# A change to a kernel

A Trainium2 kernel in Tile. Each change is traced through the code before it is run; then its result is given, and at the end why.

## The inputs

From the reference program:

~~~python
D_MODEL = 1024
BATCH = 1
SEQ = 1024
DEPTH = 2
SB_HEADS = 8
SB_HEAD_DIM = 64
SB_WIDTH = SB_HEADS * SB_HEAD_DIM
RET_HEADS = 4
RET_HEAD_DIM = 128
RET_WIDTH = RET_HEADS * RET_HEAD_DIM
EVEN_IN = 3 * SB_WIDTH + 4 * RET_WIDTH
GLA_HEADS = 4
GLA_DK = 128
GLA_DV = 256
GLA_K_WIDTH = GLA_HEADS * GLA_DK
GLA_V_WIDTH = GLA_HEADS * GLA_DV
GLA_GATE_RANK = 16
GLA_GATE_TAU = 16.0
ODD_IN = 2 * GLA_K_WIDTH + 2 * GLA_V_WIDTH + GLA_GATE_RANK
D_FF = 2816
CONV_WIDTH = 3
Q_BLOCK = 128
RET_CHUNK = 128
GLA_CHUNK = 64
ROPE_BASE = 10000.0
EPS = 1e-6
N_EVEN = (DEPTH + 1) // 2
N_ODD = DEPTH // 2
kernel_name = "hybrid_stickbreak_retention_gla_convffn"
_drawn_inputs = setup_inputs
def setup_inputs(seed: int = 0) -> dict:
    key = jax.random.key(seed)
    ks = jax.random.split(key, 20)
    f32 = jnp.float32
    def nrm(k, shape, scale):
        return jax.random.normal(k, shape, f32) * scale
    return {
        'x': nrm(ks[0], (BATCH, SEQ, D_MODEL), 1.0),
        'mix_norm_g': 1.0 + nrm(ks[1], (DEPTH, D_MODEL), 0.02),
        'even_w_in': nrm(ks[2], (N_EVEN, D_MODEL, EVEN_IN), D_MODEL ** -0.5),
        'sb_q_gain': 1.0 + nrm(ks[3], (N_EVEN, SB_HEAD_DIM), 0.02),
        'sb_k_gain': 1.0 + nrm(ks[4], (N_EVEN, SB_HEAD_DIM), 0.02),
        'ret_out_gain': 1.0 + nrm(ks[5], (N_EVEN, RET_HEAD_DIM), 0.02),
        'even_w_out': nrm(ks[6], (N_EVEN, SB_WIDTH + RET_WIDTH, D_MODEL), (SB_WIDTH + RET_WIDTH) ** -0.5),
        'odd_w_in': nrm(ks[7], (N_ODD, D_MODEL, ODD_IN), D_MODEL ** -0.5),
        'gla_w_alpha': nrm(ks[8], (N_ODD, GLA_GATE_RANK, GLA_K_WIDTH), GLA_GATE_RANK ** -0.5),
        'gla_b_alpha': nrm(ks[9], (N_ODD, GLA_K_WIDTH), 0.1),
        'gla_out_gain': 1.0 + nrm(ks[10], (N_ODD, GLA_DV), 0.02),
        'odd_w_out': nrm(ks[11], (N_ODD, GLA_V_WIDTH, D_MODEL), GLA_V_WIDTH ** -0.5),
        'ffn_norm_g': 1.0 + nrm(ks[12], (DEPTH, D_MODEL), 0.02),
        'ffn_w_up': nrm(ks[13], (DEPTH, D_MODEL, 2 * D_FF), D_MODEL ** -0.5),
        'ffn_conv_w': nrm(ks[14], (DEPTH, CONV_WIDTH, D_FF), CONV_WIDTH ** -0.5),
        'ffn_conv_b': nrm(ks[15], (DEPTH, D_FF), 0.01),
        'ffn_w_down': nrm(ks[16], (DEPTH, D_FF, D_MODEL), D_FF ** -0.5),
    }
def setup_inputs(seed=0):
    import zlib
    import numpy as np
    out = dict(_drawn_inputs(seed))
    spreads = {}
    factors = {'sb_q_gain': 8.0,
     'sb_k_gain': 8.0,
     'ret_out_gain': 4.598,
     'gla_b_alpha': 2.909,
     'gla_out_gain': 6.198,
     'ffn_norm_g': 2.784,
     'ffn_conv_b': 7.837}
    for name, (base, spread) in spreads.items():
        noise = np.random.default_rng([zlib.crc32(name.encode()), seed]).standard_normal(out[name].shape)
        drawn = base * np.exp(spread * noise) if base else spread * noise
        out[name] = __import__('jax').numpy.asarray(drawn.astype(out[name].dtype))
    for name, factor in factors.items():
        out[name] = (out[name] * factor).astype(out[name].dtype)
    return out
~~~

## The kernel

This version passes the check below. Parts that the changes do not touch are left out, as marked.

~~~python
import contextlib
import functools
import itertools
import numpy as np
import concourse.bass as bass
import concourse.tile as tile
from concourse import mybir
F32 = mybir.dt.float32
F32R = mybir.dt.float32r
BF16 = mybir.dt.bfloat16
AF = mybir.ActivationFunctionType
ALU = mybir.AluOpType
PSUM = bass.MemoryType.PSUM
P = 128
T = 1024
D = 1024
NC = 8
NF = 22
EPS = 1e-6
HALVES = (slice(0, 512), slice(512, 1024))
# ... lines 21 to 33 left out
class Trunk:
# ... lines 35 to 39 left out
    def pj(self, name, tag="pj"):
# ... lines 41 to 50 left out
    def load_weight(self, src, cols=D):
        parts = []
        for o in range(0, cols, 512):
            n = min(512, cols - o)
            raw = self.wp.tile([P, 512], F32, tag="wr", name="wr", bufs=6)[:, :n]
            self.nc.sync.dma_start(raw, src[:, o:o + n])
            parts.append(raw)
        return parts
    def operand(self, x, engine=None):
        nc = self.nc
        n = x.shape[1]
        hi = self.wp.tile([P, 512], F32R, tag="wh", name="wh", bufs=6)[:, :n]
        self.last_hi = nc.scalar.copy(hi, x).ins
        lo = self.wp.tile([P, 512], F32R, tag="wl", name="wl", bufs=6)[:, :n]
        self.last_lo = (engine or nc.gpsimd).tensor_tensor(lo, x, hi.bitcast(F32), op=ALU.subtract).ins
        return hi, lo
    def split_weight(self, src, cols=D):
        return [self.operand(raw) for raw in self.load_weight(src, cols)]
    def unit(self, ps, ops, half, c, m=P, last=NC - 1):
# ... lines 70 to 72 left out
        hi, lo = ops[c // per]
# ... lines 74 to 77 left out
    def begin(self, gen):
        if gen is not None:
            wait = next(gen, None)
            if wait is not None:
                self.pending.append([wait, gen])
# ... lines 83 to 92 left out
    def split_parts(self, srcs, ops):
        for raw in [r for src in srcs for r in self.load_weight(src)]:
            ops.append(self.operand(raw, self.split_engine))
            yield
    def work(self, units, then=None):
        for (srcs, body), after in zip(units, [u[0] for u in units[1:]] + [then]):
# ... lines 99 to 107 left out
            for i, _ in enumerate(body(ops)):
# ... lines 109 to 118 left out
    def project(self, src, evac, tag="pj"):
        def body(ops):
            for half in range(2):
                ps = self.pj("pj", tag)
                for c in range(NC):
                    self.unit(ps, ops, half, c)
                    if c == NC - 1:
                        self.begin(evac(half, ps))
                    yield
        return [src], body
    def unit_tok(self, o, ws, tb, c, start):
        nc = self.nc
        hi, lo = ws[c // 2]
        w = slice((c % 2) * 256, (c % 2 + 1) * 256)
        t = slice(tb * P, (tb + 1) * P)
# ... lines 134 to 136 left out
    def project_tok(self, srcs, evac, tags=()):
        def body(ws):
            for tp in range(4):
                ps = self.pj("pv", tags[tp] if tp < len(tags) else "pj")
                for k in range(2):
                    for c in range(NC):
                        self.unit_tok(ps[:, k * 256:(k + 1) * 256], ws, 2 * tp + k, c, c == 0)
                        if k == 1 and c == NC - 1:
                            self.begin(evac(tp, ps))
                        if c % 2:
                            yield
        return srcs, body
    def project_tok_chunks(self, ws, evac):
        pss = [self.psum.tile([P, 512], F32, tag=t, name="pv", bufs=2) for t in ("pj", "pj", "z", "z")]
        for c in range(NC):
            for tb in range(NC):
                self.unit_tok(pss[tb // 2][:, tb % 2 * 256:(tb % 2 + 1) * 256], ws, tb, c, c == 0 and tb % 2 == 0)
        for tp, ps in enumerate(pss):
            self.begin(evac(tp, ps))
    def mean(self, name, x, hi, lo):
        nc = self.nc
        nc.scalar.copy(hi, x)
        nc.vector.tensor_tensor(lo, x, hi.bitcast(F32), op=ALU.subtract)
        ps = self.stat(name)
        nc.tensor.matmul(ps, self.ones_r, hi, start=True, stop=False)
        nc.tensor.matmul(ps, self.ones_r, lo, start=False, stop=True)
        return ps
    def rsqrt(self, out, mean, tmp, k=1.0):
        nc = self.nc
        nc.scalar.activation(out, mean, AF.Ln, scale=k, bias=self.eps)
        self.last_exp = nc.scalar.activation(out, out, AF.Exp, scale=-0.5).ins
        nc.vector.scalar_tensor_tensor(tmp, mean, EPS / k, out, op0=ALU.add, op1=ALU.mult)
        nc.vector.scalar_tensor_tensor(tmp, tmp, -0.5 * k, out, op0=ALU.mult, op1=ALU.mult)
        nc.vector.scalar_tensor_tensor(out, tmp, 1.5, out, op0=ALU.add, op1=ALU.mult)
    def norm_begin(self, pool, bufs=1, tags=("ssum0", "ssum1", "nsq")):
        self.np_, self.nbufs, self.ntag, self.ntmp = pool, bufs, tags[2], None
        self.ssum = [pool.tile([P, 512], F32, tag=t, name="ssum", bufs=bufs if tags[0] == tags[1] else 1)
                     for t in tags[:2]]
        self.first_sq = [True, True]
    def square_sum(self, h, on_pool=False, add_on_pool=False, halves=(0, 1)):
        nc = self.nc
        add = (nc.gpsimd if add_on_pool else nc.vector).tensor_tensor
        for i in halves:
            s, ssum = HALVES[i], self.ssum[i]
            if self.first_sq[i]:
                nc.scalar.activation(ssum, h[:, s], AF.Square)
                self.first_sq[i] = False
                continue
            if self.ntmp is None:
                sq = self.np_.tile([P, 512], F32, tag=self.ntag, name="nsq", bufs=self.nbufs)
# ... lines 187 to 193 left out
            add(ssum, ssum, sq, op=ALU.add)
    def norm_chunk(self, c, h, gi):
# ... lines 196 to 199 left out
        hi, lo = [self.xs.tile([P, T], F32R, tag="xs", name=n, bufs=16) for n in ("xhi", "xlo")]
        for s in HALVES if c == 0 else (slice(0, T),):
            nc.scalar.activation(hi[:, s], h[:, s], AF.Copy, scale=g)
            nc.vector.scalar_tensor_tensor(lo[:, s], h[:, s], g, hi[:, s].bitcast(F32), op0=ALU.mult, op1=ALU.subtract)
        self.xhi.append(hi)
        self.xlo.append(lo)
    def norm_half(self, c, h, gi, half):
# ... lines 207 to 211 left out
        nc.scalar.activation(self.xhi[c][:, s], h[:, s], AF.Copy, scale=g)
        nc.vector.scalar_tensor_tensor(self.xlo[c][:, s], h[:, s], g, self.xhi[c][:, s].bitcast(F32),
                                       op0=ALU.mult, op1=ALU.subtract)
        self.square_sum(h, add_on_pool=True, halves=(half,))
    def norm_end(self, tok):
        nc = self.nc
        self.rstd = self.cp.tile([P, T], F32, tag="rstd", name="rstd", bufs=1)
        for s, ssum, tag in zip(HALVES, self.ssum, ("st", "O")):
            ps = self.stat("pn", tag)
            nc.tensor.matmul(ps, self.ones_d, ssum, start=True, stop=True)
            tmp = self.np_.tile([P, 512], F32, tag=self.ntag, name="ntmp", bufs=self.nbufs)
            self.rsqrt(self.rstd[:, s], ps, tmp)
        if tok:
            ps = self.stat("pt")
            for tb in range(NC):
                nc.tensor.matmul(ps[:, tb:tb + 1], self.ssum[tb // 4][:, tb % 4 * P:(tb % 4 + 1) * P],
                                 self.ones_d[:, 0:1], start=True, stop=True)
            self.rstd_tok = self.cp.tile([P, NC], F32, tag="rstdt", name="rstdt", bufs=1)
            tmp = self.np_.tile([P, NC], F32, tag="ntmpt", name="ntmpt", bufs=1)
            self.rsqrt(self.rstd_tok, ps[:, :NC], tmp)
    def out_left(self, wsrc, d, get, engine, early):
        nc = self.nc
        raw = {}
        def load(k):
            unit, o = {"11": (d, 0), "12": (d, 512), "21": (d + 4, 0), "22": (d + 4, 512)}[k]
            raw[k] = get(k) if k in ("21", "22") else self.wp.tile([P, 512], F32, tag="wr", name="wr", bufs=6)
            nc.sync.dma_start(raw[k], wsrc[unit][:, o:o + 512])
        def operand(k):
            return self.operand(raw[k], engine)
        def add(o, a, b, op=ALU.subtract):
            nc.gpsimd.tensor_tensor(raw[o], raw[a], raw[b], op=op)
        def sums():
            load("21")
            load("22")
            raw["s2"] = get("s2")
# ... lines 247 to 268 left out
    def out_lefts(self, wsrc, ds, n, engine=None, early=False):
        def get(i):
            def f(k):
                if i == 0 and k != "s2" and engine is None and not early:
                    return self.wp.tile([P, 512], F32, tag="wr", name="wr", bufs=6)
                return self.lg.tile([P, 512], F32, tag="glo" if k == "22" or (i == 0 and k == "21") else "ghi",
                                    name="wr", bufs=3)
            return f
        ops = [self.out_left(wsrc, d, get(i), engine, early) for i, d in enumerate(ds)]
# ... lines 278 to 282 left out
    def out_sum(self, cat, k, c, engine):
# ... lines 284 to 290 left out
        engine.tensor_tensor(o, a, b, op=ALU.subtract)
    def out_hi(self, cat, k, c):
# ... lines 293 to 296 left out
        return self.nc.scalar.copy(self.right[c][k][0], b).ins
    def out_lo(self, cat, k, c, engine):
        i, j = c, c + 4
        b = cat[i if k in (1, 5, 7) else j][:, HALVES[k in (3, 5, 6)]]
        hi, lo = self.right[c][k]
        return engine.tensor_tensor(lo, b, hi.bitcast(F32), op=ALU.subtract).ins
# ... lines 303 to 312 left out
    def out_first(self, cat, res, norm, mm, gate):
# ... lines 314 to 317 left out
        self.slot = {(c, k): o + c for k, o in ((7, 0), (5, 4), (4, 8), (1, 12), (2, 16), (3, 20), (6, 24))
                     for c in range(4)}
# ... lines 320 to 326 left out
        group = self.out_group((0, 1), self.lefts, self.h, res, True)
        H = functools.partial(self.out_hi, cat)
        L = functools.partial(self.out_lo, cat)
        with tc.manual_schedule(engines=self.MANUAL):
            for c in range(4):
                sm(5, c, g)
            next(norm)
            next(norm)
# ... lines 335 to 338 left out
            next(norm)
            for c in range(4):
                L(1, c, g if c == 3 else v)
            for _ in norm:
# ... lines 343 to 346 left out
            next(group)
# ... lines 348 to 365 left out
        return group
    def out_group(self, ds, ops, h, res, part, cs=range(4)):
# ... lines 368 to 370 left out
        begin = {}
# ... lines 372 to 386 left out
        def sums(block, bank, end):
            for p, d in enumerate(ds):
                d, s = d + (4 if block[0] == "2" else 0), HALVES[block[1] == "2"]
                if (block, p) not in begin:
                    begin[block, p] = h[d][:, s] if not part else \
                        self.rr.tile([P, 512], F32, tag="rr", name="rr", bufs=8)
                    nc.sync.dma_start(begin[block, p], res[d][:, s])
                x = begin[block, p]
# ... lines 395 to 417 left out
    def sb_qk(self, pool, begin=None):
# ... lines 419 to 422 left out
        def split(st, s, ts, key):
# ... lines 424 to 427 left out
            for hd in range(2):
# ... lines 429 to 431 left out
                nc.vector.scalar_tensor_tensor(low, st[own], gain[own], t.bitcast(F32), op0=ALU.mult, op1=ALU.subtract)
# ... lines 433 to 435 left out
        def evac(tp, ps):
            if begin and tp > 1:
                e = [begin() for _ in range(2)]
            else:
                e = [pool.tile([P, 512], F32, tag=t, name=t, bufs=2) for t in ("e0", "e1")]
            es[tp] = e[0]
            rt = self.rstd_tok[:, 2 * tp:2 * tp + 2]
            for j in range(2):
                js = slice(j * 256, (j + 1) * 256)
                nc.scalar.activation(e[1][:, js], ps[:, js], AF.Square, scale=rt[:, j:j + 1])
            r = pool.tile([P, 8], F32, tag="r8", name="r8", bufs=4)
            nc.vector.tensor_reduce(r, e[1].rearrange("p (a b) -> p a b", b=64), axis=mybir.AxisListType.X, op=ALU.add)
            rt = rt.unsqueeze(2).broadcast_to([P, 2, 4])
            if begin:
                nc.vector.tensor_scalar(r, r, 1.0 / 64, None, op0=ALU.mult)
                m, r = r, pool.tile([P, 8], F32, tag="r9", name="r9", bufs=4)
                self.rsqrt(r, m, m)
                nc.vector.tensor_tensor(r.rearrange("p (a b) -> p a b", b=4), r.rearrange("p (a b) -> p a b", b=4), rt, op=ALU.mult)
                yield 1
            else:
                nc.vector.tensor_scalar(r, r, 1.0 / 64, EPS, op0=ALU.mult, op1=ALU.add)
                nc.gpsimd.tensor_tensor(r, r, self.mhalf.broadcast_to([P, 8]), op=ALU.pow)
                r3 = r.rearrange("p (a b) -> p a b", b=4)
                nc.gpsimd.tensor_tensor(r3, r3, rt, op=ALU.mult)
                yield W1
            nc.vector.tensor_tensor(e[0].rearrange("p (a b) -> p a b", b=64), ps.rearrange("p (a b) -> p a b", b=64),
                                    r.unsqueeze(2).broadcast_to([P, 8, 64]), op=ALU.mult)
            if tp % 2 == 0:
                return
            s = HALVES[tp // 2]
            yield W2
            for i, ts in enumerate((q, k)):
                st = self.stat("st")
                for j in range(4):
                    o = j % 2 * 256 + i * P
                    nc.tensor.transpose(st[:, j * P:(j + 1) * P], es[tp - 1 + j // 2][:, o:o + P], self.ident)
                split(st, s, ts, i)
                yield W3
        return q, k, evac
    def sb_attend(self, q, k, v, vc, cat, pool):
# ... lines 476 to 502 left out
        def back(w, qb, hd, b, e, end):
            n = e - b
            tp = self.psum.tile([P, 512], F32, tag="T", name="T", bufs=2)
            for j in range(n // P):
                js = slice(j * P, (j + 1) * P)
                nc.tensor.transpose(tp[:, js], w[:, js], self.ident)
            wt = pool.tile([P, 512], F32, tag="wt", name="wt", bufs=2)
            (nc.vector.tensor_copy if hd else nc.scalar.copy)(wt[:, :n], tp[:, :n])
# ... lines 511 to 536 left out
    def ret_rope(self, src, pool):
        nc = self.nc
        rot = self.lp.tile([P, T], F32, tag="L", name="rot", bufs=10)
        def evac(half, ps):
            s = HALVES[half]
            t = pool.tile([P, 512], F32, tag="e0", name="e0", bufs=2)
            u = pool.tile([P, 512], F32, tag="e1", name="e1", bufs=2)
            nc.vector.tensor_tensor(t, ps, self.cos[:, s], op=ALU.mult)
            nc.vector.tensor_tensor(u[0:64], ps[64:128], self.sin[64:128, s], op=ALU.mult)
            nc.vector.tensor_tensor(u[64:128], ps[0:64], self.sin[0:64, s], op=ALU.mult)
            nc.gpsimd.tensor_tensor(rot[:, s], t, u, op=ALU.add)
        return rot, self.project(src, evac)
    def ret_attend(self, h, q, k, v, vc, cat, pool, com):
# ... lines 550 to 554 left out
        for s in HALVES:
            tp = self.psum.tile([P, 512], F32, tag="T", name="kzT", bufs=2)
            for j in range(4):
                o = s.start + j * P
                nc.tensor.transpose(tp[:, j * P:(j + 1) * P], k[:, o:o + P], self.ident)
            nc.scalar.activation(kz[:, s], tp, AF.Copy, scale=zeta)
            yield 1
        state = None
        for half, s in enumerate(HALVES):
            sc = self.psum.tile([P, 512], F32, tag="T", name="sc", bufs=2)
# ... lines 565 to 599 left out
            def norm(s=s, sq=sq, o=o, last=(h == 3 and half == 1)):
                hi = com.tile([P, 512], F32R, tag="e0", name="e4h", bufs=2) if last else \
                    pool.tile([P, 512], F32R, tag="e4", name="e4h", bufs=1)
                lo = pool.tile([P, 512], F32R, tag="e2", name="e6", bufs=1)
                nc.scalar.copy(hi, sq)
                nc.vector.tensor_tensor(lo, sq, hi.bitcast(F32), op=ALU.subtract)
                yield 2
                ps = self.stat("rs")
                nc.tensor.matmul(ps, self.ones_r, hi, start=True, stop=False)
                nc.tensor.matmul(ps, self.ones_r, lo, start=False, stop=True)
                yield 1
                e = pool.tile([P, 512], F32, tag="e4", name="e4", bufs=1)
                ex = self.epsxi[:, h * P:(h + 1) * P].unsqueeze(1).broadcast_to([P, 4, P])
                nc.vector.scalar_tensor_tensor(sq.rearrange("p (a b) -> p a b", b=P),
                                               ps.rearrange("p (a b) -> p a b", b=P), 8.0, ex,
                                               op0=ALU.mult, op1=ALU.add)
                nc.scalar.activation(e, sq, AF.Ln)
                nc.scalar.activation(e, e, AF.Exp, scale=-0.5)
                yield 2
                nc.vector.tensor_tensor(sq, sq, e, op=ALU.mult)
                nc.vector.scalar_tensor_tensor(sq, sq, -0.5, e, op0=ALU.mult, op1=ALU.mult)
                nc.vector.tensor_tensor(o, o, e, op=ALU.mult)
                if h == 3:
                    nc.vector.scalar_tensor_tensor(cat[:, s], sq, 1.5, o, op0=ALU.add, op1=ALU.mult)
                else:
                    nc.vector.scalar_tensor_tensor(o, sq, 1.5, o, op0=ALU.add, op1=ALU.mult)
                    nc.gpsimd.tensor_tensor(cat[:, s], cat[:, s], o, op=ALU.mult)
            if h == 3 and half == 1:
                self.last_norm = norm()
            else:
                self.begin(norm())
    def gate_products(self):
        ps = [self.pj("pj") for _ in range(2)]
# ... lines 633 to 642 left out
    def gate(self, cat, res, pool, ps, mm):
        nc, norm = self.nc, self.last_norm
        self.lefts = self.out_lefts(self.a["wo_e"], (0, 1), 2)
        u = [None, None]
        def evac(half, step):
            s = HALVES[half]
            if step == 0:
                t = pool.tile([P, 512], F32, tag="e0", name="e0", bufs=2)
                nc.vector.tensor_tensor(t, ps[half], self.rstd[:, s], op=ALU.mult)
                u[half] = t
                i = nc.scalar.activation(t, t, AF.Silu)
                if half == 1:
                    with self.tc.issue_after(i.ins):
                        nc.scalar.preload_act_table_set("natural_log_exp_and_others")
                return i.ins
            else:
                return nc.vector.tensor_tensor(cat[7][:, s], cat[7][:, s], u[half], op=ALU.mult).ins
        return self.out_first(cat, res, norm, mm, evac)
    def mixer_constants(self, pool, even=True):
# ... lines 662 to 664 left out
        self.zeros = pool.tile([P, 1], F32, name="zeros")
        self.ident_bf = pool.tile([P, P], BF16, name="ident_bf")
        self.mneg = pool.tile([P, P], BF16, name="mneg")
        neg = self.wp.tile([P, 512], F32, tag="wr", name="neg", bufs=6)[:, :P]
        nc.sync.dma_start(neg, a["con"][:, 2 * P:])
        nc.vector.tensor_copy(self.ident_bf, self.ident)
        nc.vector.tensor_copy(self.mneg, neg)
        nc.vector.memset(self.zeros, 0.0)
        self.zeros = self.zeros.broadcast_to([P, 512])
    def even_mixer(self, wpre, res):
        nc, tc, a = self.nc, self.tc, self.a
        self.pending, self.ahead, self.split_engine = [], None, None
        cat = [self.ap.tile([P, T], F32, tag="ac", name="cat", bufs=8) for _ in range(NC)]
        def values(com, u, tags=()):
            v = com.tile([P, NC, 256], F32, tag="v", name="v", bufs=2)
            def evac(tp, ps):
                for tb in (2 * tp, 2 * tp + 1):
                    nc.scalar.activation(v[:, tb, :], ps[:, tb % 2 * 256:(tb % 2 + 1) * 256], AF.Copy,
                                         scale=self.rstd_tok[:, tb:tb + 1])
            return v, self.project_tok([a["we_v"][u, 0], a["we_v"][u, 1]], evac, tags)
        with tc.tile_pool(name="lp", bufs=1, reuse_waits="tile") as self.lp, \
                tc.tile_pool(name="com", bufs=1, reuse_waits="tile") as com:
            self.mixer_constants(com)
            with tc.tile_pool(name="sb", bufs=1, reuse_waits="tile") as pool:
                def qk(p):
                    free = iter(("w", "wt", "w", "wt"))
                    def begin():
                        t = next(free)
                        return pool.tile([P, 512], F32, tag=t, name=t, bufs=3 if t == "w" else 2)
                    q, k, evac = self.sb_qk(com, begin if p == 0 else None)
                    if p == 0:
                        self.project_tok_chunks(wpre, evac)
                        return q, k
                    return q, k, self.project_tok([a["we_v"][4 + p, 0], a["we_v"][4 + p, 1]], evac)
                def raw_gate(h):
                    def evac(half, ps):
                        c = cat[4 + h][:, HALVES[half]]
                        nc.vector.tensor_tensor(c, ps, self.rstd[:, HALVES[half]], op=ALU.mult)
                        t = com.tile([P, 512], F32, tag="e1", name="sg", bufs=2)
                        self.gate_sig = nc.scalar.activation(t, c, AF.Sigmoid).ins
                        nc.gpsimd.tensor_tensor(c, c, t, op=ALU.mult)
                    return self.project(a["we_t"][8 + h], evac)
# ... lines 707 to 719 left out
                ROT(nc).tensor_tensor(self.cos, self.cos, self.rstd, op=ALU.mult)
                ROT(nc).tensor_tensor(self.sin, self.sin, self.rstd, op=ALU.mult)
# ... lines 722 to 742 left out
            with tc.tile_pool(name="ret", bufs=1, reuse_waits="tile") as pool:
# ... lines 744 to 767 left out
                group = self.gate(cat, res, com, ps, mm)
        return cat, group
# ... lines 770 to 779 left out
    def direct(self, c, k, x, g):
        nc = self.nc
        hi, lo = self.right[c][k] = self.op(self.slot[c, k])
        nc.scalar.activation(hi, x, AF.Copy, scale=g)
        nc.vector.scalar_tensor_tensor(lo, x, g, hi.bitcast(F32), op0=ALU.mult, op1=ALU.subtract)
    def gla_split(self, k, c, x, engine):
        nc = self.nc
        hi, lo = self.right[c][k] = self.op(self.slot[c, k])
        i = nc.scalar.copy(hi, x)
        engine.tensor_tensor(lo, x, hi.bitcast(F32), op=ALU.subtract)
        return i.ins
    def gla_mixed(self, cs, h, keep=()):
# ... lines 792 to 794 left out
        for i, c in enumerate(cs):
            ga, gb = [self.gains[:, 2 * NC + d:2 * NC + d + 1] for d in (c, c + 4)]
            x, y, z = h[c][:, t1], keep[i] if keep else h[c][:, t2], h[c + 4][:, t2]
            t[c] = x, y, z
            nc.vector.tensor_scalar(x, x, ga, None, op0=ALU.mult)
            nc.vector.scalar_tensor_tensor(y, h[c][:, t2], ga, x, op0=ALU.mult, op1=ALU.subtract)
            nc.vector.scalar_tensor_tensor(z, z, gb, y, op0=ALU.mult, op1=ALU.subtract)
            t2_hi = self.t2_hi = self.gla_split(6, c, z, nc.vector)
        yield
        for c in cs:
            x, y, z = t[c]
            nc.vector.tensor_tensor(x, z, x, op=ALU.subtract)
# ... lines 807 to 810 left out
        for c in cs:
            z, w = t[c][2], h[c + 4][:, t1]
            gb = self.gains[:, 2 * NC + c + 4:2 * NC + c + 5]
            nc.vector.scalar_tensor_tensor(w, w, gb, z, op0=ALU.mult, op1=ALU.subtract)
            self.gla_split(4, c, w, nc.vector)
    def pair_raw(self, u, v):
        raw = {}
        for k, src, s in (("11", u, 0), ("21", v, 0), ("22", v, 1), ("12", u, 1)):
            raw[k] = self.load_weight(src[:, s * 512:(s + 1) * 512], 512)[0]
        return raw
    def project_pair(self, u, v, fin, pool, s2, ahead=False):
# ... lines 822 to 830 left out
                banks[bank] = self.psum.tile([P, 512], F32, tag="T" if bank == "z" else "pj", name="pp", bufs=2)
# ... lines 832 to 843 left out
        nc.scalar.copy(p, product("x", 1))
# ... lines 845 to 847 left out
        nc.scalar.copy(p2, product("x", 6))
        yield
        nc.scalar.copy(p7, product("z", 7))
# ... lines 851 to 857 left out
    def value_operands(self, hp, s):
# ... lines 859 to 861 left out
        raw = {}
        for k, src in (("11", u[0]), ("21", v[0]), ("22", v[1]), ("12", u[1])):
            raw[k] = self.load_weight(src[:, cs], 512)[0]
        return self.up_operands(raw, self.wp.tile([P, 512], F32, tag="wr", name="ws", bufs=6))
    def gla_values(self, s, ops, vt):
# ... lines 867 to 884 left out
        def out(bank, t, cols, first=False):
            for i in range(4):
# ... lines 887 to 889 left out
                if first and s == 0:
                    nc.scalar.copy(o, ps)
# ... lines 892 to 913 left out
    def gla_decay(self, h, ga, pool, fac):
# ... lines 915 to 917 left out
        for s in HALVES:
            ps = self.stat("al", ("st", "O")[s.start > 0])
            nc.tensor.matmul(ps, self.walpha[:, h * P:(h + 1) * P], ga[:, s], start=True, stop=True)
# ... lines 921 to 925 left out
            nc.vector.tensor_tensor(sp, l, sp, op=ALU.subtract)
            nc.vector.tensor_tensor_scan(sp, self.reset, sp, 0.0, op0=ALU.mult, op1=ALU.add)
        sp3 = ek.rearrange("p (a b) -> p a b", b=P)
        nc.vector.tensor_tensor(fac[:, :7], sp3[:, :7, 127], sp3[:, :7, 63], op=ALU.subtract)
# ... lines 930 to 933 left out
        nc.vector.tensor_tensor(sp3, sp3, mid.unsqueeze(2).broadcast_to([P, NC, P]), op=ALU.subtract)
        nc.scalar.activation(eq, ek, AF.Exp, scale=-1.0 / 16)
        nc.scalar.activation(ek, ek, AF.Exp, scale=1.0 / 16)
        nc.vector.tensor_tensor(eq, eq, self.rstd, op=ALU.mult)
        nc.gpsimd.tensor_tensor(ek, ek, self.rstd2, op=ALU.mult)
# ... lines 939 to 949 left out
    def gla_gates(self, h, o, pool, s2, later=None):
        nc = self.nc
        def fin(block, x):
# ... lines 953 to 955 left out
            nc.vector.tensor_tensor(t, x, self.rstd[:, s], op=ALU.mult)
# ... lines 957 to 966 left out
    def gla_attend(self, h, q, k, v, fac, pool):
# ... lines 968 to 970 left out
        cat = [self.ap.tile([P, T], F32, tag="ac", name="go", bufs=8) for _ in range(2)]
        for s in HALVES:
            tp = self.psum.tile([P, 512], F32, tag="z", name="gkT", bufs=2)
            for j in range(4):
                o = s.start + j * P
                nc.tensor.transpose(tp[:, j * P:(j + 1) * P], k[:, o:o + P], self.ident)
            nc.scalar.copy(kt[:, s], tp)
        state = None
        for half, s in enumerate(HALVES):
            sc = self.psum.tile([P, 512], F32, tag="T", name="gsc", bufs=2)
# ... lines 981 to 1024 left out
    def odd_mixer(self, start, dec, outs, res):
        nc, tc, a = self.nc, self.tc, self.a
        def pool(name, side="left"):
            return tc.alloc_tile_pool(name=name, bufs=1, side=side, reuse_waits="tile")
        h, first, mixed, keep = start
        def decay_input():
            raw = self.load_weight(a["wod_a"], P)[0].rearrange("p (c m) -> p c m", m=16)
            w = self.wp.tile([P, 512], F32R, tag="wh", name="wa", bufs=6)[:, :256]
            w3 = w.rearrange("p (c m) -> p c m", m=32)
# ... lines 1034 to 1040 stand in the diff
                    c += 4 * (k in (2, 3))
                    nc.tensor.matmul(o[:32], w[:, c * 32:c * 32 + 32], hi, start=(first and c % 4 == 0), stop=False,
                                     skip_group_check=True)
                    nc.tensor.matmul(o[:16], w[:, c * 32:c * 32 + 16], lo, start=False, stop=(last and c % 4 == 3),
                                     skip_group_check=True)
            add(ps[0], 1, True, True)
            nc.scalar.copy(t, ps[0][:32])
            add(ps[1], 2, True, True)
            add(ps[0], 5, False, False)
# ... lines 1050 to 1056 stand in the diff
        for _ in self.gla_values(0, first, v[0]):
            pass
        t2_hi = self.t2_hi
        for i, (x, half) in enumerate(self.late):
            with self.tc.issue_after(t2_hi) if i > 1 else contextlib.nullcontext():
                self.square_sum(x, add_on_pool=False, halves=(half,))
        self.norm_end(False)
        keep.release()
        self.np_.release()
        ops = self.value_operands(0, 1)
        ops = itertools.chain([next(ops) for _ in range(1)], ops)
        p1 = pool("gla1")
        fac = [p1.tile([P, NC], F32, name=f"fac{h}") for h in range(4)]
        self.mixer_constants(p1, False)
        for _ in self.gla_mixed((2, 3), h):
            pass
# ... lines 1073 to 1081 stand in the diff
        self.rstd2 = dp.tile([P, T], F32, name="rstd2")
        nc.vector.tensor_tensor(self.rstd2, self.rstd, self.rstd, op=ALU.mult)
        decay_input()
        work = self.gla_values(1, ops, v[0])
        e = [None] * 4
        def decay(h):
            e[h] = self.gla_decay(h, ga, dp, fac[h])
            if h > 0:
                for i, t in enumerate(e[h]):
                    nc.sync.dma_start(dec[2 * h - 2 + i], t)
        def step(n):
            for _ in itertools.islice(work, n):
                pass
        step(2)
        decay(0)
        step(2)
        decay(1)
        step(2)
        decay(2)
        step(7)
        self.gla_qk(0, *e[0], p1, s2())
        decay(3)
        dp.release()
        p2 = pool("gla2")
        later = []
        for h in range(4):
            if h > 0:
                e[h] = [self.ap.tile([P, T], F32, tag="ac", name="e", bufs=8) for _ in range(2)]
                for i, t in enumerate(e[h]):
# ... lines 1111 to 1128 left out
        cat = []
# ... lines 1130 to 1135 left out
        old, self.slot = self.right, dict(zip([(c, k) for k in (1, 2, 3, 6, 7, 5, 4) for c in range(4)], free))
# ... lines 1137 to 1139 left out
        hi, lo = functools.partial(self.out_hi, cat), functools.partial(self.out_lo, cat)
# ... lines 1141 to 1154 left out
        group = self.out_group((0, 1), [itertools.chain(iter(m), o) for m, o in zip(self.made, self.lefts)],
                               self.h, res, True, (0, 1, 3, 2))
        with tc.manual_schedule(engines=self.MANUAL):
# ... lines 1158 to 1195 left out
            next(group)
# ... lines 1197 to 1203 left out
            next(group)
# ... lines 1205 to 1224 left out
            next(group)
# ... lines 1226 to 1232 left out
            next(group)
# ... lines 1234 to 1237 left out
            for _ in group:
# ... lines 1239 to 1241 left out
    def ffn_direct(self, c, k, h, gi):
# ... lines 1243 to 1245 left out
        hi, lo = self.right[c][k] = self.op(self.slot[c, k])
        nc.scalar.activation(hi, h[d][:, s], AF.Copy, scale=g)
        nc.vector.scalar_tensor_tensor(lo, h[d][:, s], g, hi.bitcast(F32), op0=ALU.mult, op1=ALU.subtract)
    def ffn_mixed(self, cs, h, gi, tmp):
# ... lines 1250 to 1253 left out
        def split(c, k, x, engine):
            hi, lo = self.right[c][k] = self.op(self.slot[c, k])
            i = nc.scalar.copy(hi, x)
            j = engine.tensor_tensor(lo, x, hi.bitcast(F32), op=ALU.subtract)
            return i.ins, j.ins
        for c in cs:
            ga, gb = [self.gains[:, gi * NC + d:gi * NC + d + 1] for d in (c, c + 4)]
            x, y, z = t[c] = tmp(c)
            v.tensor_scalar(x, h[c][:, t1], ga, None, op0=ALU.mult)
            v.scalar_tensor_tensor(y, h[c][:, t2], ga, x, op0=ALU.mult, op1=ALU.subtract)
            v.scalar_tensor_tensor(z, h[c + 4][:, t2], gb, y, op0=ALU.mult, op1=ALU.subtract)
            split(c, 6, z, v)
        for c in cs:
            x, y, z = t[c]
            v.tensor_tensor(x, z, x, op=ALU.subtract)
# ... lines 1269 to 1271 left out
        for c in cs:
            z = t[c][2]
            gb = self.gains[:, gi * NC + c + 4:gi * NC + c + 5]
            v.scalar_tensor_tensor(z, h[c + 4][:, t1], gb, z, op0=ALU.mult, op1=ALU.subtract)
            last = split(c, 4, z, v)
        return last
    def up_weights(self, layer, j):
        a = self.a
        raw = {}
        for k, unit, s in (("11", j, 0), ("21", NF + j, 0), ("22", NF + j, 1), ("12", j, 1)):
            raw[k] = self.load_weight(a["wup"][layer, unit][:, s * 512:(s + 1) * 512], 512)[0]
        return raw
    def up_operands(self, raw, s2):
        g = self.nc.gpsimd.tensor_tensor
        a11, a12, a21, a22 = [raw[k] for k in ("11", "12", "21", "22")]
        yield self.operand(a11)
        yield self.operand(a12)
        g(a21, a11, a21, op=ALU.subtract)
        g(s2, a22, a21, op=ALU.subtract)
# ... lines 1291 to 1295 left out
        g(a12, a12, s2, op=ALU.subtract)
        yield self.operand(a12)
    def ffn_up(self, layer, j, pools, gout, stores, first=None, mid=None, stats=None):
# ... lines 1299 to 1331 left out
        nc.scalar.copy(p, x)
# ... lines 1333 to 1337 left out
        nc.scalar.copy(p2, product("x", 6))
        nc.scalar.copy(p7, product("z", 7))
# ... lines 1340 to 1345 left out
        ev(u[:, 2:514], u[:, 2:514], self.rstd[:, t1], ALU.mult)
        ev(u[:, 514:], product("x", 3), self.rstd[:, t2], ALU.mult)
# ... lines 1348 to 1351 left out
        ev(uc, uc, self.rstd, ALU.mult)
# ... lines 1353 to 1358 left out
    def load_a(self, g, k, m):
# ... lines 1360 to 1363 left out
        if k in ("11", "12"):
            t = self.wp.tile([P, 512], F32, tag="wr", name="wr", bufs=6)
# ... lines 1366 to 1369 left out
    def load_b(self, g, k, m):
# ... lines 1371 to 1374 left out
        if k in ("11", "21"):
            t = self.lg.tile([P, 512], F32, tag={"11": "ghi", "21": "glo"}[k], name="gb", bufs=3)
# ... lines 1377 to 1380 left out
    def mix_a(self, g, k, m):
        tt = self.nc.gpsimd.tensor_tensor
        a11, a21, a22 = [self.da[g, m, i] for i in ("11", "21", "22")]
        if k == 1:
            tt(a21, a11, a21, op=ALU.subtract)
        else:
            s2 = self.da[g, m, "s2"] = self.da.get((g, m, "s2")) or self.stage_a(g, m, "s2")
            tt(s2, a22, a21, op=ALU.subtract)
    def mix_b(self, g, m):
# ... lines 1390 to 1393 left out
        tt(b12, b22, b12, op=ALU.subtract)
        tt(t2, b12, b11, op=ALU.add)
    def prep_a(self, g, k, m):
# ... lines 1397 to 1402 left out
        elif k == 3:
            tt(a12, a12, s2, op=ALU.subtract)
# ... lines 1405 to 1409 left out
    def prep_b(self, g, k, m):
# ... lines 1411 to 1415 left out
        if k == 5:
            tt(b11, b22, t2, op=ALU.subtract)
        elif k == 4:
            tt(b21, b21, t2, op=ALU.subtract)
        x = {1: b11, 2: b21, 6: t2, 7: b12, 5: b11, 4: b21, 3: b22}[k]
        hi, lo = self.op(self.dslot[m, k])
        nc.scalar.copy(hi, x)
        tt(lo, x, hi.bitcast(F32), op=ALU.subtract)
# ... lines 1424 to 1428 left out
    def ffn_down(self, h, after, before_last):
# ... lines 1430 to 1455 left out
        for i, (g, k) in enumerate(steps):
# ... lines 1457 to 1475 left out
    def layer(self, cat, group, wout, res, gi, layer, after, final, gsp):
# ... lines 1477 to 1484 left out
        if not final:
# ... lines 1486 to 1492 left out
            with contextlib.ExitStack() as st:
                for i in self.after:
                    st.enter_context(tc.issue_after(i))
                for k in (None, 7, 5, 4):
                    if k is not None:
                        self.out_right(cat, k, range(4))
                    next(group, None)
        begin = self.last_sum
        for _ in self.out_group((2, 3), self.out_lefts(wout, (2, 3), 0, nc.vector), h, res, False):
# ... lines 1502 to 1504 left out
        self.slot = dict(zip([(c, k) for c in range(2) for k in (1, 2, 3, 6, 7, 5, 4)] +
                             [(c, k) for k in (1, 3, 2, 6, 7, 5, 4) for c in (2, 3)], free))
# ... lines 1507 to 1511 left out
        self.norm_begin(self.lg, 3, ("glo", "glo", "glo"))
        t = wk[1].tile([P, T], F32, tag="uc", name="nsq", bufs=1)
        self.ntmp = [t[:, s] for s in HALVES] + [self.lg.tile([P, 512], F32, tag="glo", name="nsq", bufs=3)]
        def tmp(c):
            if c < 3:
                return [self.lg.tile([P, 512], F32, tag="ghi", name="bt", bufs=3) for _ in range(3)]
            u, v = [wk[1].tile([P, T], F32, tag="g", name="bt", bufs=2) for _ in range(2)]
            return u[:, :512], u[:, 512:], v[:, :512]
        for c in range(2):
            with tc.issue_after(begin):
# ... lines 1522 to 1535 left out
        first = [ops, mid, lambda: self.norm_end(False)]
# ... lines 1537 to 1585 left out
        def before_last():
            if not final:
# ... lines 1588 to 1593 left out
                self.norm_begin(self.lg, 3, ("ghi", "ghi", "glo"))
# ... lines 1595 to 1608 left out
        mixed = self.gla_mixed((0, 1), h, [self.lg.tile([P, 512], F32, tag="ghi", name="y", bufs=3),
# ... lines 1610 to 1612 left out
    def run(self):
        nc, tc, a = self.nc, self.tc, self.a
        with tc.tile_pool(name="cp", bufs=1) as self.cp, \
                tc.tile_pool(name="ap", bufs=1) as self.ap, \
                tc.tile_pool(name="wp", bufs=1) as self.wp, \
                tc.tile_pool(name="dp", bufs=1, space=bass.MemoryType.DRAM) as dp:
            self.psum = tc.alloc_tile_pool(name="psm", bufs=1, space=PSUM)
# ... lines 1620 to 1626 left out
            ps = self.psum.tile([P, 512], F32, tag="T", name="warm", bufs=2)
            for _ in range(WARM):
                nc.tensor.matmul(ps[:, :P], warm, warm, start=True, stop=True)
            wpre = []
            h = []
            for c in range(NC):
                t = self.ap.tile([P, T], F32, tag="ac", name="x", bufs=8)
                if c == 0:
                    wraw = self.load_weight(a["we_v"][4, 0][:, :512], 512)
                    wpre.append(self.operand(wraw[0], nc.vector))
# ... lines 1637 to 1642 left out
                if c == 1:
                    wpre.append(self.operand(wraw[0]))
                if c == 3:
                    wpre += self.split_weight(a["we_v"][4, 1])
            self.ones_r = cp.tile([P, P], F32R, name="ones_d")
            self.ones_d = self.ones_r.bitcast(F32)
            ones = self.wp.tile([P, 512], F32, tag="wr", name="ones", bufs=6)[:, :P]
            nc.vector.memset(ones, 1.0 / 1024)
            nc.vector.tensor_copy(self.ones_r, ones)
# ... lines 1652 to 1661 left out
            nc.vector.tensor_scalar(self.cols[:, 0:1], self.cols[:, 0:1], 0.125, None, op0=ALU.mult)
            spill = [dp.tile([P, T], F32, name=f"spill{c}") for c in range(NC)]
            with tc.tile_pool(name="nrm0", bufs=1, reuse_waits="tile") as np_:
                self.norm_begin(np_, 4)
                for c in range(NC + LAG):
                    if c < NC:
                        self.norm_chunk(c, h[c], 0)
                    if c >= LAG:
                        d = c - LAG
                        self.square_sum(h[d], on_pool=d in SQP, add_on_pool=d in ADP)
                self.norm_end(True)
            res = [a["xT"][c] for c in range(NC)]
            cat, group = self.even_mixer(wpre, res)
            gsp = [dp.tile([P, T], F32, name=f"g{j}") for j in range(NF)]
            def after0(d, s, h):
                nc.sync.dma_start(spill[d][:, s], h[d][:, s])
                self.gla_block(d, HALVES.index(s), h[d])
            def after1(d, s, h):
                nc.sync.dma_start(self.out[d * P:(d + 1) * P, s], h[d][:, s])
            start = self.layer(cat, group, a["wo_e"], res, 1, 0, after0, False, gsp)
            dec = [dp.tile([P, T], F32, name=f"dec{i}") for i in range(6)]
            outs = [dp.tile([P, T], F32, name=f"outs{i}") for i in range(6)]
# ... lines 1684 to 1686 left out
def _units(w, m):
    k, n = w.shape
    return np.ascontiguousarray(
        w.reshape(NC, P, n // m, m).transpose(2, 1, 0, 3).reshape(n // m, P, NC * m))
def _units_tok(w):
    k, n = w.shape
    return np.ascontiguousarray(
        w.reshape(2, 4, P, n // 256, 256).transpose(3, 0, 2, 1, 4).reshape(n // 256, 2, P, 1024))
def _constants():
    con = np.zeros((P, 3 * P), np.float32)
    j = np.arange(P)[:, None]
    i = np.arange(P)[None, :]
    con[:, :P] = j == i
    con[:, P:2 * P] = i >= j
    con[:, 2 * P:] = np.where(i >= j, -2.0 ** 100, 0.0)
    inv = np.float32(10000.0) ** (-np.arange(64, dtype=np.float32) / np.float32(64))
    ang = (np.arange(T, dtype=np.float32)[None, :] * inv.astype(np.float32)[:, None]).astype(np.float32)
    cos, sin = np.cos(ang.astype(np.float64)), np.sin(ang.astype(np.float64))
    rope = np.stack([np.concatenate([cos, cos]), np.concatenate([sin, -sin])]).astype(np.float32)
    lg = np.log1p(-np.exp2(-5.0 - np.arange(4)))
    pos = np.arange(P)
    zeta = np.exp(lg[:, None] * (127 - pos)) * 128.0 ** -0.5
    dcol = np.exp(-lg[:, None] * (pos + 1)) * 128.0 ** -0.5
    epsxi = EPS * np.exp(-2 * lg[:, None] * (pos + 1))
    epsxi = np.broadcast_to(epsxi.reshape(1, 512), (P, 512))
    return (con, rope, zeta.T.astype(np.float32), dcol.T.astype(np.float32),
            np.ascontiguousarray(epsxi.astype(np.float32)))
def _layout(i):
    f = {k: np.asarray(v) for k, v in i.items()}
# ... lines 1716 to 1718 left out
    cols = np.zeros((P, 24), np.float32)
# ... lines 1720 to 1726 left out
    gains = np.stack([f["mix_norm_g"][0], f["ffn_norm_g"][0], f["mix_norm_g"][1], f["ffn_norm_g"][1]])
    conv = np.concatenate([f["ffn_conv_w"], f["ffn_conv_b"][:, None, :]], axis=1)
    return {
        "xT": np.ascontiguousarray(f["x"][0].T).reshape(NC, P, T),
        "gains": np.ascontiguousarray(gains.reshape(4, NC, P).transpose(2, 0, 1).reshape(P, 32)),
        "cols": cols,
# ... lines 1733 to 1739 stand in the diff
        "wo_e": _units(f["even_w_out"][0], P),
        "wod_t": _units(np.concatenate([wo[:, 0:1024], wo[:, 2048:3072]], axis=1), P),
        "wod_v": _units_tok(wo[:, 1024:2048]),
        "wod_a": _units(wo[:, 3072:3088], 16)[0],
        "wo_o": _units(f["odd_w_out"][0], P),
        "wup": np.stack([_units(f["ffn_w_up"][l], P) for l in range(2)]),
        "wdn": f["ffn_w_down"].reshape(2, NF, P, D),
    }
def kernel(**inputs):
# ... lines 1749 to 1758 left out
    return np.ascontiguousarray(r.results[0]["out_0_dram"].T)[None]
~~~

## The check

Each version is built for the chip and then run in the instruction-level simulator with its race detector on. The run must end, and the outputs must be finite and agree with the reference within bounds. A version can fail by a data race, a semaphore race, a deadlock, NaN or inf, wrong values, a read of memory that it has not written, or a refusal by the build. The simulator fills memory that was never written with NaN and refuses most reads of bytes that still belong to an earlier tile. Tile gives a tile its slot at its first write; tiles of one tag take their slots in the order in which the code first writes them, while other ready work may be reordered; a deadlock over slots is found when the kernel is built.

## Change 1, to the kernel above

~~~diff
--- before.py
+++ after.py
@@ -1034,7 +1034,7 @@
             nc.scalar.copy(w3[:, :, :16], raw)
             nc.gpsimd.tensor_tensor(w3[:, :, 16:], raw, w3[:, :, :16].bitcast(F32), op=ALU.subtract)
             ps = [self.pj("pa") for _ in range(2)]
-            t = self.wp.tile([P, 512], F32, tag="wr", name="t", bufs=6)[:32]
+            t = dp.tile([32, 512], F32, tag="gr", name="t", bufs=1)
             def add(o, k, first, last):
                 for c in range(4):
                     hi, lo = self.right[c][k]
@@ -1050,7 +1050,11 @@
             add(ps[0], 3, False, True)
             nc.vector.tensor_tensor(t, ps[1][:32], t, op=ALU.add)
             for x, s in zip((t, ps[0][:32]), HALVES):
-                nc.vector.tensor_tensor(ga[:, s], x, self.rstd[:32, s], op=ALU.mult)
+                raw = dp.tile([32, 512], F32, tag="gr", name="gr", bufs=1)
+                nc.vector.tensor_tensor(raw, x, self.rstd[:32, s], op=ALU.mult)
+                nc.scalar.copy(ga[:32, s], raw)
+                nc.scalar.copy(ga[64:, s], raw)
+                nc.vector.tensor_tensor(ga[32:64, s], raw, ga[:32, s].bitcast(F32), op=ALU.subtract)
         v = [self.vp.tile([P, NC, 512], F32, tag="v", name="gv", bufs=1)]
         for _ in mixed:
             pass
@@ -1073,9 +1077,12 @@
         def s2():
             return p1.tile([P, 512], F32, tag="s2", name="s2", bufs=1)
         dp = pool("dec")
-        ga = dp.tile([32, T], F32, tag="ga", name="ga")
-        self.walpha = dp.tile([32, 512], F32, name="walpha")
-        nc.sync.dma_start(self.walpha, a["walpha"])
+        ga = dp.tile([96, T], F32R, tag="ga", name="ga")
+        self.walpha = dp.tile([96, 512], F32R, name="walpha")
+        raw = dp.tile([96, 512], F32, tag="gr", name="walpha", bufs=1)
+        nc.sync.dma_start(raw, a["walpha"])
+        nc.scalar.copy(self.walpha, raw)
+        nc.gpsimd.tensor_tensor(self.walpha[64:], raw[64:], self.walpha[64:].bitcast(F32), op=ALU.subtract)
         self.reset = dp.tile([P, 512], BF16, name="reset")
         nc.vector.memset(self.reset, 1.0)
         nc.vector.memset(self.reset.rearrange("p (a b) -> p a b", b=P)[:, :, 0:1], 0.0)
@@ -1733,7 +1740,7 @@
         "con": con,
         "rope": rope,
         "epsxi": epsxi,
-        "walpha": np.concatenate([f["gla_w_alpha"][0]] * 2),
+        "walpha": np.concatenate([f["gla_w_alpha"][0]] * 6),
         "conv": np.ascontiguousarray(conv.reshape(2, 4, NF, P).transpose(0, 3, 2, 1).reshape(2, P, NF * 4)),
         "we_t": _units(np.concatenate([we[:, 1536:2560], we[:, 3072:3584]], axis=1), P),
         "we_v": _units_tok(np.concatenate([we[:, 1024:1536], we[:, 2560:3072], we[:, :1024].reshape(D, 2, 4, P).transpose(0, 2, 1, 3).reshape(D, 1024)], axis=1)),
~~~

### Trace

1. The diff, hunk by hunk.
 - In `decay_input`, `t` moves from pool `wp`, tag `"wr"` (6 slots, sliced to 32 rows), to pool `dp`, tag `"gr"`, shape [32, 512], `bufs=1`.
 - In the closing loop, the direct write of `ga[:, s]` becomes four instructions through a new tile `raw`, also `dp`, tag `"gr"`, `bufs=1`. The destinations are `ga` rows 0–31, 64–95 and 32–63.
 - At the `dec` pool, `ga` grows from [32, T] F32 to [96, T] F32R and `walpha` from [32, 512] F32 to [96, 512] F32R. A staging tile `raw` [96, 512] joins tag `"gr"`, `bufs=1`, with one DMA, one ScalarE copy and one GpSimd subtraction.
 - In `_layout`, the host copies of `gla_w_alpha` go from 2 to 6.

2. Is the arithmetic still right? The unchanged matmuls in `add` put hi-weight by hi-input plus hi-weight by lo-input in rows 0–15, and lo-weight by hi-input in rows 16–31. The gate input is therefore row r plus row r+16, which two stacked copies of the weight sum up. Now `ga` holds hi (0–31), lo (32–63), hi (64–95). `walpha` holds rounded W in rows 0–63 and `raw[64:] - walpha[64:]` in rows 64–95. The contraction gives hi·Whi + lo·Whi + hi·Wlo over each 32-row pair. The only missing product is lo·Wlo, which is small. Six copies of 16 rows make 96 rows, matching `raw` at [96, 512]. The mathematics holds.

3. Are the operands legal?
 - `nc.scalar.copy(ga[64:, s], raw)` reads partitions 0–31 and writes 64–95. It has one input, and a shift to another 32-row start is a form that `ret_rope` also has (`u[0:64]` from `ps[64:128]`).
 - `nc.vector.tensor_tensor(ga[32:64, s], raw, ga[:32, s].bitcast(F32), ...)` has both SBUF inputs starting at partition 0, so the different-quadrant hazard for VectorE does not arise.
 - `nc.gpsimd.tensor_tensor(self.walpha[64:], raw[64:], ...)` has both inputs and the output at 64, all in SBUF. GpSimd touches no PSUM here.
 - The loop's first VectorE instruction has `x` in SBUF (`t`) on the first trip and in PSUM on the second, so at most one input comes from PSUM.
 - In `gla_decay`, `nc.tensor.matmul(ps, self.walpha[:, h * P:(h + 1) * P], ga[:, s], ...)` now has K = 96, M = 128, N = 512 with both sides F32R. The output is one 2 KiB bank. Nothing exceeds the array.

4. Are all bytes of `ga` and `walpha` written before the matmul? Rows 0–31, 32–63 and 64–95 of `ga` are each written for both halves. `nc.scalar.copy(self.walpha, raw)` covers all 96 rows, then rows 64–95 are overwritten in place by the subtraction. Tile tracks those dependences. Each is written through an F32R view, so the rounded form is what the matmul reads. No unwritten row remains.

5. Do the new Python names resolve? `decay_input` is defined before `dp` and `ga`, but it is called after `dp = pool("dec")` and `ga = dp.tile(...)`. Its own `raw`, from `load_weight`, is last used in the subtraction into `w3[:, :, 16:]`, before the loop rebinds it. The outer `raw` for `walpha` is a separate variable. Nothing dangles.

6. How many slots does tag `"gr"` have, and who takes them? Every `dp.tile` call with that tag that is printed says `bufs=1`, so there is one slot, sized to the largest: 512 F32, or 2048 bytes per partition. First writes in code order are:
 - A: the `walpha` staging tile, by `nc.sync.dma_start(raw, a["walpha"])`;
 - B: `t`, by `nc.scalar.copy(t, ps[0][:32])`;
 - C: `raw` of half 0, by `nc.vector.tensor_tensor(raw, x, ...)`;
 - D: `raw` of half 1, by the same line on the second trip.

7. Does A to B hand over? A's readers are the ScalarE copy into `walpha` and the GpSimd subtraction. Both come before `decay_input()` and neither needs B. Once both finish, A is released and B takes the slot. This closes.

8. Does B to C hand over? B's accessors are the `nc.scalar.copy(t, ps[0][:32])`, the in-place `nc.vector.tensor_tensor(t, ps[1][:32], t, op=ALU.add)`, and whatever reads `t` in the loop. The loop is `for x, s in zip((t, ps[0][:32]), HALVES)`. On trip 0, `x` is `t`, `s` is columns 0–511, and `raw` is C. The instruction is `nc.vector.tensor_tensor(raw, x, self.rstd[:32, s], op=ALU.mult)`, that is, C = `t` × `rstd`.
 This instruction is C's first write, so C must receive its slot there. The only slot belongs to B. B is released only after all its accessors are done, and the last accessor is this very instruction, which reads `t`. The instruction waits for a release that waits for the instruction.

9. Can anything break that ring? A second slot would, but each call says `bufs=1`. An in-place reuse of the bytes would need the output to be the same tile, but C is a separate `dp.tile` call. Reordering cannot help, since the edge runs from the instruction to itself. The old code had no such ring: its loop wrote `ga` directly, and `t` lived in the six-slot tag `"wr"`. The `reuse_waits="tile"` argument of the pool is not explained by the printed code, yet it could not give a reader and its replacement the same live bytes as different tiles without clobbering the input's tile.

10. Does the second trip matter? There `x` is `ps[0][:32]` in PSUM, and D would need C released after its two copies and one subtraction, none of which reads D. That handover would work, so the fault is confined to trip 0.

11. Is a space refusal likely earlier? `ga` keeps 4096 bytes per partition and `walpha` keeps 2048, because more rows do not lengthen a partition. Tag `"gr"` adds 2048 bytes per partition to `dec`. The full total cannot be formed from the printed lines, and the growth is small.

12. Weighing. The self-dependence in step 8 holds on every schedule and is met while slots are assigned, before any simulation. A space refusal is only a remote alternative. Values, operand rules and written bytes all closed. The forecast is a deadlock over the single `"gr"` slot, found at build, at the first trip of the loop that scales `t` into `raw`.

Verdict before the run: it deadlocks (chance of passing: 4 in 100).

### Result

The version deadlocked.

~~~text
DeadlockException: Deadlock detected!
Tile gr_12452 (needed by I-12453, InstTensorTensor from kernel.py::1054) is waiting for a slot of tag 'gr' (without tag= or offset=, a tile's tag is its name) of pool 'dec' (bufs=1); all of that tag's slots are held by t_12417.
Tile pp_12814 (needed by I-12815, InstMatmult from kernel.py::836) is waiting for a slot of tag 'pj' of pool 'psm' (bufs=2); all of that tag's slots are held by pa_12415, pp_12796.
Tile wh_13211 (needed by I-13212, InstTensorCopy from kernel.py::63) is waiting for a slot of tag 'wh' (without tag= or offset=, a tile's tag is its name) of pool 'wp' (bufs=6); all of that tag's slots are held by wh_12810, wh_13108, wh_13126, wh_13152, wh_13169, wh_13188.
Tile wr_13547 (needed by I-13548, InstDMACopy from kernel.py::56) is waiting for a slot of tag 'wr' (without tag= or offset=, a tile's tag is its name) of pool 'wp' (bufs=6); all of that tag's slots are held by wr_13101, wr_13103, wr_13265, wr_13267, wr_13269, wr_13271.
If the tiles on a line above must be live at the same time, raise bufs= for their tag or give some of them another tag.
  line 1763, in kernel: with tile.TileContext(nc) as tc:
~~~

## Trying a fix

Step 8 found this: gr_12452, needed by I-12453 at line 1054, is the loop's `raw`, and t_12417 is the `t` that this instruction reads from the one slot. The lines for `pj`, `wh` and `wr` likely follow. Scaling into `t` itself needs no second slot.

~~~diff
--- before.py
+++ after.py
@@ -1051,5 +1051,5 @@
             nc.vector.tensor_tensor(t, ps[1][:32], t, op=ALU.add)
             for x, s in zip((t, ps[0][:32]), HALVES):
-                raw = dp.tile([32, 512], F32, tag="gr", name="gr", bufs=1)
+                raw = t
                 nc.vector.tensor_tensor(raw, x, self.rstd[:32, s], op=ALU.mult)
                 nc.scalar.copy(ga[:32, s], raw)
~~~

Trip 0 scales `t` in place and trip 1 overwrites it from `ps[0][:32]` after the two copies and the subtraction have read it, an order that Tile keeps. Tag `"gr"` then holds only the `walpha` staging tile and `t`, which hand over once. No space is added. What remains is a space refusal or a fault in left-out users of `ga` or `walpha`, hidden so far by the deadlock; both look less likely than a pass. Chance of passing: 85 in 100.

The patched version passed the check.

The run confirms the cause: with `raw = t` the loop needs no second slot of `"gr"`, and the build ends. The patch cures the fault for the check and keeps the split into three row groups. The patched version was not run on a chip.

## Why change 1 failed

Step 8 decides the case by two rules on slots: the check's text says that a tile gets its slot at its first write, and Tile frees a slot only when every accessor of its tile is done. Before the change, `t` lived in tag `"wr"` and the loop wrote straight into `ga`, so no instruction both read a tile and claimed that tile's slot.

On a chip. The build stops while the instructions are being ordered, so no program exists and nothing reaches a chip.

The trace in hindsight. Step 8 decided it: "The instruction waits for a release that waits for the instruction", which the message bears out. The count of four first writes to one slot in step 6 holds. Step 9's aside on `reuse_waits="tile"` rested on unexplained behaviour, but the message settles that it gave no escape. Step 11 left the space total open; the patched version keeps the same tags and sizes in pool `dec` and built, so space was no obstacle. The values and operand forms of steps 2 to 4 were not run in the failing version. The patched version keeps that arithmetic, with the scaled half in `t`, and its pass bears them out as a whole. No second fault showed.

To carry over. When a change adds a tile to a tag, look for a first write that comes while every slot of the tag is held by tiles that this instruction, or work that must wait for it, still has to access; that first write never gets its slot. With one slot, a single instruction that reads the current tile and first writes the next is enough, since it waits on its own completion.
